# A change to a kernel

A Trainium2 kernel in Tile. Each change is traced through the code before it is run; then its result is given, and at the end why.

## The inputs

From the reference program:

~~~python
D_MODEL = 1024
BATCH = 1
SEQ = 512
DEPTH = 4
DEC_BATCH = 8
DEC_SEQ = 4
PAST_LEN = 4096
PAGE_SIZE = 128
N_MIXERS = 4
N_POOL_L = (DEPTH + 3) // 4
N_CONV_L = (DEPTH + 2) // 4
N_GM_L = (DEPTH + 1) // 4
N_SC_L = DEPTH // 4
POOL_WINDOWS = (2, 4, 8, 16)
N_POOL_GROUPS = len(POOL_WINDOWS)
POOL_GROUP = D_MODEL // N_POOL_GROUPS
POOL_BUF = max(POOL_WINDOWS) - 1
CONV_WIDTH = 31
D_CONV = D_MODEL
CONV_BUF = CONV_WIDTH - 1
CHUNK = 128
D_GM = D_MODEL
N_GM_GROUPS = 4
GM_GROUP = D_GM // N_GM_GROUPS
SC_WIDTH = 3
SC_BUF = SC_WIDTH - 1
D_FF = -(-8 * D_MODEL // (3 * 256)) * 256
EPS = 1e-6
kernel_name = 'hybrid_pool_conv_gmlp_shortconv_decode_step'
_drawn_inputs = setup_inputs
def setup_inputs(seed: int = 0) -> dict:
    key = jax.random.key(seed)
    ks = iter(jax.random.split(key, 40))
    f32 = jnp.float32
    def nrm(shape, scale):
        return jax.random.normal(next(ks), shape, f32) * scale
    def gain(shape):
        return 1.0 + nrm(shape, 0.1)
    D = D_MODEL
    return {
        'x_prompt': nrm((BATCH, SEQ, D), 1.0),
        'x_sample': nrm((DEC_BATCH, DEC_SEQ, D), 1.0),
        'state_pool': nrm((N_POOL_L, DEC_BATCH, POOL_BUF, D), 1.0),
        'state_conv': nrm((N_CONV_L, DEC_BATCH, CONV_BUF, D_CONV), 0.5),
        'state_shortconv': nrm((N_SC_L, DEC_BATCH, SC_BUF, D), 1.0),
        'norm_mix': gain((DEPTH, D)),
        'norm_ffn': gain((DEPTH, D)),
        'norm_final': gain((D,)),
        'pool_w': nrm((N_POOL_L, N_POOL_GROUPS, POOL_GROUP, POOL_GROUP), POOL_GROUP ** -0.5),
        'pool_scale': gain((N_POOL_L, D)),
        'conv_w_in': nrm((N_CONV_L, D, 2 * D_CONV), D ** -0.5),
        'conv_b_in': nrm((N_CONV_L, 2 * D_CONV), 0.02),
        'conv_dw': nrm((N_CONV_L, CONV_WIDTH, D_CONV), CONV_WIDTH ** -0.5),
        'conv_dw_b': nrm((N_CONV_L, D_CONV), 0.02),
        'conv_ln_g': gain((N_CONV_L, D_CONV)),
        'conv_ln_b': nrm((N_CONV_L, D_CONV), 0.02),
        'conv_w_out': nrm((N_CONV_L, D_CONV, D), D_CONV ** -0.5),
        'gm_w_in': nrm((N_GM_L, D, 2 * D_GM), D ** -0.5),
        'gm_ln_g': gain((N_GM_L, D_GM)),
        'gm_ln_b': nrm((N_GM_L, D_GM), 0.02),
        'gm_w_s': nrm((N_GM_L, N_GM_GROUPS, CHUNK, CHUNK), CHUNK ** -0.5),
        'gm_b_s': gain((N_GM_L, N_GM_GROUPS, CHUNK)),
        'gm_w_out': nrm((N_GM_L, D_GM, D), D_GM ** -0.5),
        'sc_w_in': nrm((N_SC_L, D, 3 * D), D ** -0.5),
        'sc_conv': nrm((N_SC_L, SC_WIDTH, D), SC_WIDTH ** -0.5),
        'sc_w_out': nrm((N_SC_L, D, D), D ** -0.5),
        'ffn_w_in': nrm((DEPTH, D, 2 * D_FF), D ** -0.5),
        'ffn_w_out': nrm((DEPTH, D_FF, D), D_FF ** -0.5),
    }
def setup_inputs(seed=0):
    import zlib
    import numpy as np
    out = dict(_drawn_inputs(seed))
    spreads = {}
    factors = {'conv_b_in': 2.752, 'conv_ln_b': 4.567, 'gm_ln_b': 2.86}
    for name, (base, spread) in spreads.items():
        noise = np.random.default_rng([zlib.crc32(name.encode()), seed]).standard_normal(out[name].shape)
        drawn = base * np.exp(spread * noise) if base else spread * noise
        out[name] = __import__('jax').numpy.asarray(drawn.astype(out[name].dtype))
    for name, factor in factors.items():
        out[name] = (out[name] * factor).astype(out[name].dtype)
    return out
~~~

## The kernel

This version passes the check below. Parts that the changes do not touch are left out, as marked.

~~~python
from contextlib import ExitStack
import concourse.bass as bass
import concourse.tile as tile
from concourse import mybir
from concourse._compat import with_exitstack
from concourse.masks import make_identity
F32 = mybir.dt.float32
F32R = mybir.dt.float32r
I32 = mybir.dt.int32
AF = mybir.ActivationFunctionType
ALU = mybir.AluOpType
PSUM = bass.MemoryType.PSUM
P = 128
D = 1024
NC = D // P
SEQ = 512
DB, DS = 8, 4
NS = DB * DS
DFF = 2816
NF = DFF // P
HF = NF // 2
DEPTH = 4
EPS = 1e-6
RSQ = -3.0 / 16
WIN = (2, 4, 8, 16)
PB, CB, SB = 15, 30, 2
CW, SW = 31, 3
CH = 128
NG = 4
JOINT = ((0, 6), (6, 12), (12, 17), (17, 22))
LEAD = 4
HP = SEQ // 2
HW = (HP, HP + NS)
HO = (0, HP)
NT = SEQ + NS
TW = HP + NS
ST = NT // 2
SX = ST - HP
C_MIX = 0
C_FFN = C_MIX + DEPTH * NC
C_FIN = C_FFN + DEPTH * NC
C_PSC = C_FIN + NC
C_CB = C_PSC + NC
C_DW = C_CB + 2 * NC
C_DWB = C_DW + CW * NC
C_LNG = C_DWB + NC
C_LNB = C_LNG + NC
C_SC = C_LNB + NC
N_COL = C_SC + SW * NC
PM = {
# ... lines 51 to 53 left out
PM_A = 1088
PM_COLS = 1536
# ... lines 56 to 63 left out
):
    nc = tc.nc
    A, B = 0, 1
    cp = ctx.enter_context(tc.tile_pool(name="cp", bufs=1))
    ap = ctx.enter_context(tc.tile_pool(name="ap", bufs=NBUF))
    wp = ctx.enter_context(tc.tile_pool(name="wp", bufs=1))
    sp = ctx.enter_context(tc.tile_pool(name="sp", bufs=1))
    pp = ctx.enter_context(tc.tile_pool(name="pp", bufs=8, space=PSUM))
# ... lines 72 to 74 left out
        def __init__(self, eng, size, per, fixed, least=0.0):
            self.eng, self.size, self.per, self.fixed, self.t = eng, size, per, fixed, 0.0
            self.least = least
        def __getattr__(self, name):
            fn = getattr(self.eng, name)
            if "dma" in name:
                return fn
            def call(*a, **k):
                n = 1
                for d in self.size(a, k).shape[1:]:
                    n *= d
                self.t += max(self.fixed + n * self.per + FIX.get(name, 0.0), self.least)
                return fn(*a, **k)
            return call
    def operand(a, k):
        for key in ("in_", "in0", "out"):
            if key in k:
                return k[key]
        return a[1] if len(a) > 1 and hasattr(a[1], "shape") else a[0]
# ... lines 94 to 96 left out
    def T(name, dt=F32):
        return ap.tile([P, TW], dt, tag="A", name=name)
    def PS(name):
        return pp.tile([P, 512], F32, tag="ps", name=name)
    def b3(v, n=DB):
        return v.rearrange("p (b l) -> p b l", b=n)
    x = [cp.tile([P, NC, HW[h]], F32, tag=f"x{h}", name=f"x{h}") for h in (A, B)]
    colsT = cp.tile([P, N_COL], F32, tag="par", name="colsT")
    cpre = cp.tile([P, NC, CB], F32, tag="cpre", name="cpre")
    ones = cp.tile([P, P], F32, tag="ones", name="ones")
    ident = cp.tile([P, P], F32, tag="ident", name="ident")
# ... lines 108 to 110 left out
    def col(i):
        return colsT[:, i : i + 1]
    class Step:
        def __init__(self, loads, mm, evac, flush=False, fill=None):
            self.loads, self.mm, self.evac = loads, mm, evac
            self.flush, self.fill = flush, fill
    class Load:
        first = True
        def __init__(self, src, n, name, share=0, sum=False):
            self.src, self.n, self.name, self.share, self.sum = src, n, name, share, sum
            self.raw = self.hi = self.lo = None
            self.raws = [self]
        def dma(self):
            self.raw = wp.tile([P, 1024], F32, tag="raw", name=f"raw_{self.name}", bufs=NRAW)[:, : self.n]
            nc.sync.dma_start(self.raw, self.src)
        def high(self):
            self.hi = wp.tile([P, 1024], F32R, tag="hi", name=f"hi_{self.name}", bufs=AHI + 1)[:, : self.n]
            act.copy(self.hi, self.raw)
        def low(self):
            n, raw = self.n, self.raw
            if self.sum:
                self.lo = wp.tile([P, 1024], F32R, tag="lo", name=f"lo_{self.name}", bufs=ALO + 1)[:, :n]
# ... lines 133 to 140 left out
            self.lo = wp.tile([P, 1024], F32R, tag="lo", name=f"lo_{self.name}", bufs=ALO + 1)[:, :n]
# ... lines 142 to 145 left out
        def tiles(self):
            for k in range(self.n // P):
                s = slice(k * P, (k + 1) * P)
                yield self.hi[:, s], self.lo[:, s]
    class Pair:
        def __init__(self, src, name):
            self.name = name
            self.src = [src[:, i] for i in range(2)]
            self.raws = [Load(v, 1024, f"{name}_{i}") for i, v in enumerate(self.src)]
            self.s = {}
            self.ops = {k: Operand(self, k) for _, k, _ in SEVEN}
            self.ops["a11"].raws = self.raws[:1]
            self.ops["s1"].raws = self.raws[1:]
        def plain(self, k):
            i, h = int(k[1]) - 1, int(k[2]) - 1
            s = slice(512 * h, 512 * (h + 1))
            return self.raws[i].raw[:, s], self.src[i][:, s]
    class Operand:
        n = 512
        sums = {"s1": ("a21", "a22", 1), "s2": ("s1", "a11", 0), "s3": ("a11", "a21", 0), "s4": ("a12", "s2", 0)}
        def __init__(self, pair, k):
            self.pair, self.k, self.name = pair, k, f"{pair.name}_{k}"
            self.raws, self.first, self.other = [], True, None
        def value(self, k):
            return self.pair.s[k] if k in self.sums else self.pair.plain(k)[0]
        def half(self, tag, bufs):
            if self.first:
                t = wp.tile([P, 1024], F32R, tag=tag, name=f"{tag}_{self.name}", bufs=bufs)
                setattr(self, f"t{tag}", t)
                return t[:, :512]
            return getattr(self.other, f"t{tag}")[:, 512:]
        def high(self):
            k = self.k
            if k in self.sums:
                a, b, plus = self.sums[k]
                s = wp.tile([P, 512], F32, tag="ss", name=f"ss_{self.name}", bufs=NSS)
                (dve.tensor_add if plus else dve.tensor_sub)(s, self.value(a), self.value(b))
                self.pair.s[k] = s
            self.hi = self.half("hi", AHI + 1)
            act.copy(self.hi, self.value(k))
        def low(self):
            self.lo = self.half("lo", ALO + 1)
            if self.k in SUMMED:
                act.activation(self.lo, self.hi.bitcast(F32), AF.Copy, scale=-1.0)
                nc.gpsimd.dma_start(self.lo, self.pair.plain(self.k)[1], accum_op=ALU.add)
                return
            dve.tensor_sub(self.lo, self.value(self.k), self.hi.bitcast(F32))
        def tiles(self):
            for k in range(4):
                s = slice(k * P, (k + 1) * P)
                yield self.hi[:, s], self.lo[:, s]
    class Stream:
        def __init__(self):
            self.steps, self.loads = [], []
            self.raws, self.slot = [], -1
            self.nd = self.nh = self.nl = 0
            self.pending, self.side, self.jobs, self.draining = [], [], [], False
            self.held, self.fill = False, None
        def add(self, loads, mm, evac, flush=False, fill=None):
            for l in loads:
                if l not in self.loads[-6:]:
                    last = self.loads[-1] if self.loads else None
                    if isinstance(l, Operand) and isinstance(last, Operand) and last.first:
                        l.first, l.other = False, last
                    self.slot += l.first
                    l.slot = self.slot
                    self.loads.append(l)
                    self.raws += l.raws
                    l.need = len(self.raws)
            self.steps.append(Step(loads, mm, evac, flush, fill))
        def do(self, fn):
            self.steps.append(fn)
        def job(self, gen):
            self.jobs.append(gen)
        def background(self, until):
            while self.jobs and dve.t < until:
                try:
                    self.held = next(self.jobs[0]) is None
                    if self.held:
                        return
                except StopIteration:
                    self.jobs.pop(0)
        def middle(self):
            if self.held and self.fill is not None:
                self.background(pe.t - MARGIN[self.fill])
        def drain(self):
            self.draining = True
            while self.jobs:
                for _ in self.jobs.pop(0):
                    pass
            self.draining = False
        def advance(self):
            self.pending = [g for g in self.pending if next(g, self) is not self]
        def settled(self):
            self.draining = True
            while self.side:
                self.side = [g for g in self.side if next(g, self) is not self]
            self.draining = False
        def fetch(self, cur):
            at = self.loads[cur].slot if cur >= 0 else -1
            def within(i, ahead):
                return i < len(self.loads) and self.loads[i].slot <= at + ahead
            while within(self.nl, ALO) or within(self.nh, AHI):
                if self.nl < self.nh and within(self.nl, ALO):
                    self.low()
                else:
                    self.high()
            self.bring()
        def bring(self):
            done = self.loads[self.nl].need - 1 if self.nl < len(self.loads) else len(self.raws)
            while self.nd < min(done + NRAW, len(self.raws)):
                self.raws[self.nd].dma()
                self.nd += 1
        def high(self):
            self.bring()
            l = self.loads[self.nh]
            while self.nd < l.need:
                self.raws[self.nd].dma()
                self.nd += 1
            l.high()
            self.nh += 1
        def low(self):
            self.loads[self.nl].low()
            self.nl += 1
        def run(self):
            cur = -1
            for st in self.steps:
                if not isinstance(st, Step):
                    st()
                    continue
                if st.loads:
                    cur = max(cur, self.loads.index(st.loads[0]))
                dve.t, pool.t = max(dve.t, pe.t), max(pool.t, pe.t)
                self.fetch(cur)
                if st.flush:
                    while self.pending:
                        self.advance()
                self.fill = st.fill
                ps = st.mm([t for l in st.loads for t in l.tiles()])
                self.advance()
                self.pending.append(st.evac(ps))
                self.side = [g for g in self.side if next(g, self) is not self]
                if st.fill is not None:
                    self.background(pe.t - MARGIN[st.fill])
            while self.pending:
                self.advance()
    S = Stream()
    xg = {}
    def settle(most=9):
        t = max(dve.t, pool.t) + SETTLE
        while pe.t < t and most and not S.draining:
            most -= 1
            yield None
    def reached():
        t = pe.t
        while dve.t < t and not S.draining:
            yield None
    def mm(wt, acts, halves, name, ps=None, end=True):
        first = ps is None
        ps = ps or {h: PS(f"ps_{name}_{h}") for h in halves}
        last = len(wt) - 1 if end else -1
        for k, (hi, lo) in enumerate(wt):
            for i, (w, part) in enumerate(((hi, 0), (hi, 1), (lo, 0))):
                for h in halves:
                    pe.matmul(
                        ps[h][:, : HW[h]],
                        w,
                        acts[h][k][part][:, : HW[h]],
                        start=(first and k == 0 and i == 0),
                        stop=(k == last and i == 2),
                    )
            if k in (len(wt) // 3, 2 * len(wt) // 3):
                S.middle()
        return ps
    def mm_pair(wts, acts, halves, name):
        pss = [{h: PS(f"ps_{name}_{i}_{h}") for h in halves} for i in range(2)]
        n = len(wts[0])
        for k in range(n + 1):
            todo = [(k, 0, 0), (k, 1, 0)] if k < n else []
            todo += [(k - 1, 0, 1)] if k else []
            for wt, ps in zip(wts, pss):
                for kk, w, part in todo:
                    for h in halves:
                        pe.matmul(
                            ps[h][:, : HW[h]], wt[kk][w], acts[h][kk][part][:, : HW[h]],
                            start=(kk == 0 and w == 0 and part == 0), stop=(part == 1 and kk == n - 1),
                        )
        return pss
    def both(*gens):
        gens = list(gens)
        while gens:
            gens = [g for g in gens if next(g, S) is not S]
            if gens:
                yield
    def rsqrt_(ms, wv, tv, twin=None):
        wp, tp = twin or (wv, tv)
        def copied(dst, src):
            if twin:
                dve.tensor_copy(dst, src)
        dve.tensor_scalar(tv.bitcast(I32), ms.bitcast(I32), 1, None, op0=ALU.logical_shift_right)
        dve.tensor_scalar(wv.bitcast(I32), tv.bitcast(I32), -1, 0x5F3759DF, op0=ALU.mult, op1=ALU.add)
        copied(wp, wv)
        dve.tensor_mul(tp, wv, wp)
        dve.tensor_mul(tp, tp, ms)
        dve.scalar_tensor_tensor(wp, tp, -3.0, wv, op0=ALU.add, op1=ALU.mult)
        copied(wv, wp)
        dve.scalar_tensor_tensor(tp, wp, 0.25, wv, op0=ALU.mult, op1=ALU.mult)
        dve.tensor_mul(tp, tp, ms)
        copied(tv, tp)
        dve.scalar_tensor_tensor(tp, tp, -10.0 / 3, tv, op0=ALU.add, op1=ALU.mult)
        dve.scalar_tensor_tensor(wv, tp, 5.0, wv, op0=ALU.add, op1=ALU.mult)
    def scaled(out, r):
        act.activation(out, r, AF.Copy, scale=RSQ)
    def token_rsqrt(acc, halves, name, lag, mid=(None,)):
        bl = [b for b in range(5) if blocks[b][0] in halves]
        b0, b1 = bl[0], bl[-1] + 1
        ps = PS(f"st_{name}")
        ms, rs, tv = (sp.tile([P, 5], F32, tag=f"n{n}", name=f"{n}_{name}", bufs=2) for n in ("ms", "ri", "rt"))
        twin = (ps[:, 8 + b0 : 8 + b1], ps[:, 16 + b0 : 16 + b1]) if len(halves) == 1 else None
        if B in halves:
            dve.memset(ms[:, 4:5], 1.0)
        for b in bl:
            h, o, n = blocks[b]
            ts = acc[h] if isinstance(acc[h], list) else [acc[h]]
            for i, t in enumerate(ts):
                pe.matmul(
                    ps[:n, b : b + 1], t[:, o : o + n], ones[:, :1], start=(i == 0), stop=(i + 1 == len(ts))
                )
        yield from mid
        for rows, c0, c1 in ((P, b0, min(b1, 4)), (NS, 4, b1)):
            if c1 > c0:
                dve.tensor_scalar(
                    ms[:rows, c0:c1], ps[:rows, c0:c1], 1.0 / D, EPS, op0=ALU.mult, op1=ALU.add
                )
        rsqrt_(*(t[:, b0:b1] for t in (ms, rs, tv)), twin)
        yield from lag
        out = {}
        for h in halves:
            out[h] = PS(f"rp_{name}_{h}")
            for b in bl:
                hb, o, n = blocks[b]
                if hb == h:
                    pe.matmul(
                        out[h][:, o : o + n], rs[:n, b : b + 1].to_broadcast([n, P]), ident[:n, :n],
                        start=True, stop=True,
                    )
        return out
    class Norm:
        def __init__(self, gcol, name, pre=()):
            self.g, self.name, self.pre = gcol, name, pre
            self.acc = [None, None]
            self.hs = [[None] * NC, [None] * NC]
            self.r = [None, None]
            self.sq = {}
        def square(self, h, c):
            w = HW[h]
            q = self.sq[h, c] = T(f"sq_{self.name}_{h}_{c}")
            act.activation(q[:, :w], x[h][:, c, :], AF.Square)
        def add_square(self, h, c, eng):
            w = HW[h]
            q = self.sq.pop((h, c))
            if c == 0:
                self.acc[h] = q
            elif eng is None:
                self.acc[h] = [self.acc[h], q]
            else:
                eng.tensor_add(self.acc[h][:, :w], self.acc[h][:, :w], q[:, :w])
        def hi(self, h, c):
            t = T(f"hH_{self.name}_{h}_{c}", F32R)
            act.activation(t[:, : HW[h]], x[h][:, c, :], AF.Identity, scale=col(self.g + c))
            self.hs[h][c] = (t, None)
        def lo(self, h, c):
            w = HW[h]
            hi = self.hs[h][c][0]
            t = T(f"hL_{self.name}_{h}_{c}", F32R)
            dve.scalar_tensor_tensor(
                t[:, :w], x[h][:, c, :], col(self.g + c), hi[:, :w].bitcast(F32),
                op0=ALU.mult, op1=ALU.subtract,
            )
            self.hs[h][c] = (hi, t)
        def prepare(self, h, eng):
            w, nm = HW[h], f"{self.name}_{h}"
            yield
            out = yield from token_rsqrt(self.acc, (h,), nm, settle(RLAG))
            r = out[h]
            yield
            for c in range(0, NC, 2):
                vs = []
                for i in (c, c + 1):
                    v = T(f"hn_{nm}_{i}")[:, :w]
                    dve.scalar_tensor_tensor(
                        v, x[h][:, i, :], gains[:, self.g + i : self.g + i + 1], r[:, :w],
                        op0=ALU.mult, op1=ALU.mult,
                    )
                    self.hs[h][i] = split(v, w, f"h_{nm}_{i}")
# ... lines 441 to 444 left out
        def factor(self, halves):
            nm = self.name + "".join(map(str, halves))
            if len(halves) == 1:
                yield
            out = yield from token_rsqrt(self.acc, halves, nm, settle(RLAG) if len(halves) == 1 else ())
            for h, ps in out.items():
                self.r[h] = T(f"r_{nm}_{h}")
                scaled(self.r[h][:, : HW[h]], ps[:, : HW[h]])
        def first(self, ps, halves):
            if halves[0] in self.pre:
                return ps
            S.pending.append(self.factor(halves))
            return ps
        def wait(self, halves):
            while any(h not in self.pre and self.r[h] is None for h in halves):
                yield
    def feed(n, hcs, eng):
# ... lines 462 to 478 left out
    def split(src, w, name):
        hi = T(f"H_{name}", F32R)
        lo = T(f"L_{name}", F32R)
        act.copy(hi[:, :w], src)
        return hi, lo
    def split_lo(parts, src, w, eng):
        hi, lo = parts
        eng.tensor_sub(lo[:, :w], src, hi[:, :w].bitcast(F32))
    def add_x(ps, h, c):
        w = HW[h]
        dve.tensor_add(x[h][:, c, :], ps[:, :w], x[h][:, c, :])
    def cols_of(src, name, share, sum=False):
        return [Load(src[:, i], 1024, f"{name}_{i}", share, sum) for i in range(2)]
    def operands(n, st):
        while n.r[B] is None:
            yield None
        def part(name):
            return T(f"{name}_{n.name}")[:, :ST]
        for c in range(NC // 2):
            if c == NC // 2 - 1:
                while not st["led"]:
                    yield None
            b = {}
# ... lines 502 to 526 left out
    def seven(pairs, st, out):
        def product(k, wt, name):
            ps = PS(name)
            for i, (hi, lo) in enumerate(wt):
                xh, xl = st[k][i]
                for m, (w, v) in enumerate(((hi, xh), (hi, xl), (lo, xh))):
                    pe.matmul(ps[:, :ST], w, v[:, :ST], start=(i == 0 and m == 0), stop=(i == 3 and m == 2))
            return ps
        def add(pair, k, ps, other):
            t = pair.s[k] = T(f"{k}_{pair.name}")
            dve.tensor_add(t[:, :ST], ps[:, :ST], pair.s[other][:, :ST])
            return t
# ... lines 539 to 558 left out
        for pair in pairs:
            for k, left, right in SEVEN:
                S.add([pair.ops[left]], lambda wt, p=pair, k=k, r=right: product(r, wt, f"{k}_{p.name}"),
                      lambda ps, p=pair, k=k: evac(p, k, ps), flush=(pair is pairs[0] and k == "p1"))
    def ffn(layer, n, nxt, halves=(0, 1), rel=False, fill=None, tail=0, free=False, phases=((0, HF), (HF, NF))):
        eng = pool if rel else dve
        hn = "".join(map(str, halves))
        joint = phases is JOINT
        st = {"led": False}
        for pi, (j0, j1) in enumerate(phases):
            K = j1 - j0
            final_phase = pi + 1 == len(phases)
            acts = [[None] * K, [None] * K]
            sil = {}
            def late(end):
                return fill + int(end) if fill is not None else None
            def go(j, ps):
                return n.first(ps, halves) if j == 0 else ps
            def gate_evac(ps, j):
                yield from n.wait(halves)
                for h in halves:
                    w = HW[h]
                    t = sil[j, h] = T(f"t_{layer}_{j}_{h}")
                    if h in n.pre:
                        act.activation(t[:, :w], ps[h][:, :w], AF.Silu)
                        continue
                    dve.tensor_mul(t[:, :w], ps[h][:, :w], n.r[h][:, :w])
                    act.activation(t[:, :w], t[:, :w], AF.Silu)
                yield
            def up_evac(ps, j, acts, j0):
                yield from n.wait(halves)
                q = {}
                for h in halves:
                    w = HW[h]
                    q[h] = ps[h] if len(halves) == 1 and h in n.pre else T(f"q_{layer}_{j}_{h}")
                    f = sil[j, h] if h in n.pre else n.r[h]
                    dve.tensor_mul(q[h][:, :w], ps[h][:, :w], f[:, :w])
                for h in halves:
                    w = HW[h]
                    t = sil.pop((j, h))
                    if h not in n.pre:
                        dve.tensor_mul(q[h][:, :w], q[h][:, :w], t[:, :w])
                    acts[h][j - j0] = split(q[h][:, :w], w, f"p_{layer}_{j}_{h}")
# ... lines 602 to 621 left out
            lead = range(j0, j1)
            if joint:
                lead = range(j0, max(j0, min(j1, LEAD)))
            for j in lead:
                lg, lu = cols_of(w_fin[layer, j], f"fi{layer}_{j}_{hn}", bool(rel), joint)
                if j == 0 and len(halves) in PAIRS:
                    S.add([lg, lu], lambda wt: go(0, mm_pair((wt[:NC], wt[NC:]), n.hs, halves, f"gu{layer}")),
                          lambda ps, acts=acts: both(gate_evac(ps[0], 0), up_evac(ps[1], 0, acts, 0)),
                          flush=True, fill=late(False))
                    continue
                S.add([lg], lambda wt, j=j: go(j, mm(wt, n.hs, halves, f"g{layer}_{j}")),
                      lambda ps, j=j: gate_evac(ps, j), flush=(j == j0), fill=late(j > j1 - 3))
                S.add([lu], lambda wt, j=j: mm(wt, n.hs, halves, f"u{layer}_{j}"),
                      lambda ps, j=j, acts=acts, j0=j0: up_evac(ps, j, acts, j0), fill=late(j > j1 - 3))
                if joint and j == 0:
                    S.do(lambda: S.job(operands(n, st)))
            if joint:
                if pi == 0:
                    S.do(lambda: st.update(led=True))
                    S.do(S.drain)
                pairs = [Pair(w_fin[layer, j], f"w{layer}_{j}") for j in range(lead.stop, j1)]
                for j, p in zip(range(lead.stop, j1), pairs):
                    p.j = j
                seven(pairs, st, lambda p, k, t, acts=acts, j0=j0: seven_out(p, k, t, acts, j0))
            def out_evac(ps, m, hs, last):
                for h in hs:
                    add_x(ps[h], h, m)
                if last and layer + 1 < DEPTH:
                    yield from feed(nxt, [(h, m) for h in hs], eng)
                elif last:
                    for h in hs:
                        nxt.square(h, m)
                        nxt.add_square(h, m, dve if m < NC - 1 else None)
                        gained(h, m)
                        if m == NC - 1:
                            S.pending.append(final(h))
                yield
            ks = (j0 + (K + 1) // 2, j1)
            lds = []
            for m in range(NC):
                src = w_fout[layer, m]
                nm = f"fo{layer}_{pi}_{m}_{hn}"
                cut = ((j0, ks[0]), ks)
                if joint and not (final_phase and m >= NC - tail):
                    cut = ((j0, j1),)
                lds.append([
                    Load(src[:, a * P : b * P], (b - a) * P, f"{nm}_{a}", bool(rel)) for a, b in cut
                ])
            seq = [(m, halves) for m in range(NC)]
            if final_phase and tail:
                seq = [(m, halves) for m in range(NC - tail)]
                seq += [(m, (h,)) for h in halves for m in range(NC - tail, NC)]
            for i, (m, hs) in enumerate(seq):
                if len(hs) == 1 and tail and hs[0] == B:
                    part = {}
                    def piece(wt, m, i0, part=part):
                        part["ps"] = mm(wt, {B: acts[B][i0:]}, (B,), f"o{layer}_{pi}_{m}", part.get("ps"), i0 > 0)
                        return part["ps"]
                    S.add(lds[m][:1], lambda wt, m=m, piece=piece: piece(wt, m, 0), lambda ps: iter(()))
                    S.add(lds[m][1:], lambda wt, m=m, piece=piece: piece(wt, m, (K + 1) // 2),
                          lambda ps, m=m, hs=hs: out_evac(ps, m, hs, True))
                    continue
                S.add(lds[m],
                      lambda wt, m=m, hs=hs, acts=acts: mm(wt, acts, hs, f"o{layer}_{pi}_{m}"),
                      lambda ps, m=m, hs=hs, last=final_phase: out_evac(ps, m, hs, last),
                      flush=(i == 0), fill=late(m > NC - 3 and not free))
    def out_proj(src, acts, n, name, halves=(0, 1), rel=False, fill=None, between=None):
        hn = "".join(map(str, halves))
        eng = pool if rel else dve
        def evac(ps, m):
            for h in halves:
                add_x(ps[h], h, m)
            yield from feed(n, [(h, m) for h in halves], eng)
        for q in range(NC // 2):
            ls = cols_of(src[q], f"{name}_{q}_{hn}", bool(rel))
            for i, l in enumerate(ls):
                m = 2 * q + i
                S.add([l], lambda wt, m=m: mm(wt, acts, halves, f"{name}_{m}"),
                      lambda ps, m=m: evac(ps, m), flush=(m == 0), fill=fill)
                if between:
                    between(m)
    consts = cp.tile([P, PM_COLS], F32, tag="consts", name="pm")
    def pm(g, kind):
        o, n, _ = PM[kind]
        return consts[:, o + g * n : o + (g + 1) * n]
    def q4(t):
        return [t[:, 256 * g : 256 * (g + 1)] for g in range(NG)]
    ht = []
    t = wp.tile([P, 1024], F32, tag="hi", name="ht_0", bufs=AHI + 1)
    ht += [q4(t), [T(f"ht_1_{g}") for g in range(NG)]]
    nc.sync.dma_start(t[:, :512], xt[0][:, :512])
    act.dma_start(t[:, 512:], xt[0][:, 512:])
    for g in range(NG):
        (act if g % 2 else nc.sync).dma_start(ht[1][g][:, :256], q4(xt[1])[g])
    gB = []
    nc.sync.dma_start(consts[:, :PM_A], pmc[:, :PM_A])
    act.dma_start(colsT, par)
    gains = cp.tile([P, C_FIN], F32, tag="gains", name="gains")
    wpool = [Load(w_pool[:, i], 1024, f"pool{i}") for i in range(2)]
    wps = {}
    for l in wpool:
        l.dma()
    nc.sync.dma_start(x[A], xA)
    warm = PS("warm")
    for i in range(WARM):
        pe.matmul(warm[:, :P], ones, ones, start=True, stop=True)
    act.activation(gains, colsT[:, :C_FIN], AF.Copy, scale=RSQ)
    spin = T("spin")
    act.activation(spin[:, :P], ones, AF.Silu)
    nf0 = Norm(C_FFN, "f0", pre=(B,))
    def pool_half(h):
        w = HW[h]
        bl = [b for b in range(5) if blocks[b][0] == h]
        nb = len(bl)
        mv = sp.tile([P, nb, 2], F32, tag=f"pmv{h}", name=f"pmv{h}")
        dve.memset(mv, 1.0)
        for i, b in enumerate(bl):
            n = blocks[b][2]
            st = sp.tile([P, NG, 6], F32, tag=f"pst{b}", name=f"pst{b}")
# ... lines 741 to 744 left out
        ms = sp.tile([P, nb], F32, tag=f"pms{h}", name=f"pms{h}")
        dve.tensor_mul(ms, mv[:, :, 0], mv[:, :, 0])
        dve.scalar_tensor_tensor(ms, ms, EPS, mv[:, :, 1], op0=ALU.add, op1=ALU.add)
        wv, tv = (sp.tile([P, nb], F32, tag=f"p{n}{h}", name=f"p{n}{h}") for n in ("ri", "rt"))
        rs = wv
        rsqrt_(ms, wv, tv)
        if h == B:
            dve.tensor_scalar(rs, rs, RSQ, None, op0=ALU.mult)
        yield 2.5
        for g in range(NG):
            for i, b in enumerate(bl):
                n = blocks[b][2]
                v = ht[b][g][:n, :256]
                if h == A:
                    dve.tensor_scalar(v, v, rs[:n, i : i + 1], RSQ, op0=ALU.mult, op1=ALU.mult)
                    continue
                if i == 0:
                    w1 = ht[1][g][:, :256]
                    pool.tensor_mul(w1, w1, gB[g][:, :256])
                dve.scalar_tensor_tensor(
                    v, v, rs[:n, i : i + 1], gB[g][:n, :256], op0=ALU.mult, op1=ALU.mult
                )
                gs = slice(256 * g, 256 * (g + 1))
# ... lines 768 to 773 left out
        def means(c):
# ... lines 775 to 777 left out
            for b in bl:
                _, o, n = blocks[b]
                if n == P:
                    mms.append((ht[b], P, o, P, pm(g, "first" if b == 0 else "same"), True))
                    if b > 0:
                        mms.append((ht[b - 1], P, o, 16, pm(g, "prev"), False))
                else:
                    mms.append((ht[b], NS, o, NS, pm(g, "new")[:NS], True))
                    mms.append((stt, DB * PB, o, NS, pm(g, "state")[: DB * PB], False))
            for i, (t, k, o, n, rhs, start) in enumerate(mms):
                pe.matmul(
                    pd[:, o : o + n], t[g][:k, (c % 2) * P : (c % 2 + 1) * P], rhs,
                    start=start, stop=(i + 1 == len(mms) or mms[i + 1][5]),
                )
            return pd
        def dsplit(c, pd):
            if h == A:
                hi, lo = dact[c] = T(f"H_d_{h}_{c}", F32R), T(f"L_d_{h}_{c}", F32R)
                g = col(C_MIX + c)
                act.activation(hi[:, :w], pd[:, :w], AF.Identity, scale=g)
                dve.scalar_tensor_tensor(
                    lo[:, :w], pd[:, :w], g, hi[:, :w].bitcast(F32), op0=ALU.mult, op1=ALU.subtract
                )
                return
            dact[c] = split(pd[:, :w], w, f"d_{h}_{c}")
            split_lo(dact[c], pd[:, :w], w, dve)
        def project(c):
            g = c // 2
            s = slice((c % 2) * P, (c % 2 + 1) * P)
            wt = [[t[:, s] for t in wps[g, k]] for k in range(2)]
            return mm(wt, {h: dact[2 * g : 2 * g + 2]}, (h,), f"pw_{c}")[h]
        def residual(c, ps):
            dve.scalar_tensor_tensor(
                x[h][:, c, :], ps[:, :w], col(C_PSC + c), x[h][:, c, :], op0=ALU.mult, op1=ALU.add
            )
        for c in range(0, NC, 2):
# ... lines 814 to 816 left out
            for i in range(2):
                dsplit(c + i, pds[i])
                if h == A:
                    v = wpool[g // 2].raw[:, (g % 2) * 512 + i * 256 : (g % 2) * 512 + (i + 1) * 256]
                    wps[g, i] = split(v, 256, f"wp_{g}_{i}")
                    split_lo(wps[g, i], v, 256, pool)
                yield 0.5
        if h == A:
# ... lines 825 to 878 left out
    at = len(S.steps) + 1 + B_LOAD
    n1 = Norm(C_MIX + NC, "n1", pre=(B,))
    ffn(0, nf0, n1, (A,), fill=0)
# ... lines 882 to 887 left out
    LS = CB + DS
    def conv_in(h, fill):
        w = HW[h]
        sig, exts = {}, {}
        def gate_evac(ps, c):
            yield from n1.wait((h,))
            t = sig[c] = T(f"ct_{h}_{c}")
            src = ps[h]
            if h not in n1.pre:
                dve.tensor_mul(t[:, :w], ps[h][:, :w], n1.r[h][:, :w])
                src = t
            act.activation(t[:, :w], src[:, :w], AF.Sigmoid, bias=col(C_CB + NC + c))
            yield
        def a_mm(wt, c):
            e = ext[h][c] = T(f"ce_{h}_{c}")
            if h == A:
                pool.memset(e[:, :CB], 0.0)
            else:
                pool.tensor_copy(e[:, :CB], cpre[:, c, :])
            if wt:
                return mm(wt, n1.hs, (h,), f"ca_{c}")
        def gate_mm(wt, c, ps=None):
            if h == B:
                for cc in ((0, 1) if c == 0 else (c + 1,)):
                    if cc < NC:
                        exts[cc] = T(f"cs_{cc}")
                        nc.sync.dma_start(exts[cc][:, : DB * LS], st_conv[cc])
            ps = ps or mm(wt, n1.hs, (h,), f"cg_{c}")
            return n1.first(ps, (h,)) if c == 0 else ps
        def a_evac(ps, c):
            yield from n1.wait((h,))
            e = ext[h][c]
            t = sig.pop(c)
# ... lines 921 to 943 left out
        def pair_mm(wt):
            pss = mm_pair((wt[:NC], wt[NC:]), n1.hs, (h,), "cga")
            a_mm(None, 0)
            gate_mm(None, 0, pss[0])
            return pss
# ... lines 949 to 959 left out
    def windows(ev, t):
        v = ev[:, :, t : t + CW]
        p, b, k = v.ap
        return bass.AP(tensor=v.tensor, offset=v.offset, ap=[p, [1, 2], b, k])
# ... lines 964 to 997 left out
        def gather():
            if c == 0:
                accm[h] = T(f"cm_{h}")
                act.copy(accm[h][:, :w], cc[:, :w])
            else:
                pool.tensor_add(accm[h][:, :w], accm[h][:, :w], cc[:, :w])
# ... lines 1004 to 1042 left out
    ffn(0, nf0, n1, (B,), rel=True, fill=0)
# ... lines 1044 to 1048 left out
    ffn(1, nf1, n2, (A,), rel=True, fill=2, free=True)
# ... lines 1050 to 1053 left out
    def gm_consts():
        k = cp.tile([P, PM_COLS], F32, tag="consts", name="gk")
# ... lines 1056 to 1076 left out
    bst = [sp.tile([P, NG, 6], F32, tag=f"bst{b}", name=f"bst{b}") for b in range(5)]
# ... lines 1078 to 1080 left out
    def gm_mm(wt, m):
        ps = mm(wt, n2.hs, (A, B), f"gv_{m}")
        return n2.first(ps, (A, B)) if m == 0 else ps
    def gm_evac(ps, m):
        yield from n2.wait((A, B))
        for h in (A, B):
            w = HW[h]
# ... lines 1088 to 1116 left out
    def gm_norm():
        mv = sp.tile([P, 5, 2], F32, tag="mv", name="mv")
# ... lines 1119 to 1121 left out
        ms = sp.tile([P, 5], F32, tag="gms", name="gms")
        dve.tensor_scalar(ms, mv[:, :, 1], EPS, None, op0=ALU.add)
        wv, tv = (sp.tile([P, 5], F32, tag=f"g{n}", name=f"g{n}") for n in ("ri", "rt"))
        rs = wv
        rsqrt_(ms, wv, tv)
        dve.tensor_scalar(rs, rs, RSQ, None, op0=ALU.mult)
        yield 3.0
        for g in range(NG):
            for b, (h, o, n) in enumerate(blocks):
# ... lines 1131 to 1137 left out
                else:
                    dve.scalar_tensor_tensor(v, v, mu, lg, op0=ALU.subtract, op1=ALU.mult)
                    dve.scalar_tensor_tensor(v, v, r, lb, op0=ALU.mult, op1=ALU.add)
                if b == 3:
                    nc.sync.dma_start(o_vp[:, g * 256 : (g + 1) * 256], v)
# ... lines 1143 to 1146 left out
    def normed_to(g):
        S.draining = True
        while g not in normed:
            next(S.jobs[0], None)
        S.draining = False
    def mix_mm(c, h):
        g = c // 2
        pmx = PS(f"mix_{c}_{h}")
        for b, (hb, o, n) in enumerate(blocks):
            if hb == h:
                pe.matmul(
                    pmx[:, o : o + n], vT[b][g][:n, (c % 2) * P : (c % 2 + 1) * P],
                    gk["ws"][:, g, :] if n == P else gk["wss"][:, g, :], start=True, stop=True,
                )
        return pmx
# ... lines 1162 to 1176 left out
    def mix_evacs(pss, hs, c):
        ys = {h: mix_evac(pss[h], c, h) for h in hs}
        yield
        for h in hs:
            split_lo(gact[h][c], ys[h][:, : HW[h]], HW[h], dve)
    def mix_step(c, hs=(0, 1)):
        S.add([], lambda wt: {h: mix_mm(c, h) for h in hs}, lambda ps: mix_evacs(ps, hs, c), flush=False)
    nf2 = Norm(C_FFN + 2 * NC, "f2")
    for q in range(NC):
        for i, l in enumerate(cols_of(w_gin[q], f"gi{q}", 0)):
            m = 2 * q + i
            S.add([l], lambda wt, m=m: gm_mm(wt, m),
                  lambda ps, m=m: gm_evac(ps, m), flush=(m == 0), fill=0)
            for c in GM_A.get(m, ()):
                S.do(lambda g=c // 2: normed_to(g))
# ... lines 1192 to 1196 left out
    def mix_b(m):
        for c in GM_B.get(16 + m, ()):
            mix_step(c, (B,))
    out_proj(w_gout, gact, nf2, "go", (A,), rel=True, between=mix_b)
    out_proj(w_gout, gact, nf2, "go", (B,))
    n3 = Norm(C_MIX + 3 * NC, "n3")
    ffn(2, nf2, n3, fill=1, phases=JOINT)
    r2 = [None, None]
    sext = [[None] * NC, [None] * NC]
# ... lines 1206 to 1210 left out
    def cg_evac(ps, c):
        yield from n3.wait((A, B))
        for h in (A, B):
            w = HW[h]
            if c == 0:
                r2[h] = T(f"r2_{h}")
                dve.tensor_mul(r2[h][:, :w], n3.r[h][:, :w], n3.r[h][:, :w])
            t = sgate[h] = T(f"st_{h}_{c}")
            dve.tensor_mul(t[:, :w], ps[h][:, :w], r2[h][:, :w])
        yield
    def xv_mm(wt, c):
        for h in (A, B):
            e = sext[h][c] = T(f"se_{h}_{c}")
            if h == A:
                pool.memset(e[:, :SB], 0.0)
        return mm(wt, n3.hs, (A, B), f"sx_{c}")
    def cg_mm(wt, c):
        for cc in ((0, 1) if c == 0 else (c + 1,)):
            if cc < NC:
                sexs[cc] = T(f"ss_{cc}")
                nc.sync.dma_start(sexs[cc][:, : DB * LS3], st_sc[cc])
        ps = mm(wt, n3.hs, (A, B), f"sc_{c}")
        return n3.first(ps, (A, B)) if c == 0 else ps
    def taps3(out, view, c):
        dve.tensor_scalar(out, view(0), col(C_SC + c), None, op0=ALU.mult)
        for k in range(1, SW):
            dve.scalar_tensor_tensor(
                out, view(k), col(C_SC + k * NC + c), out, op0=ALU.mult, op1=ALU.add
            )
    def xv_evac(ps, c):
        yield from n3.wait((A, B))
        for h in (A, B):
            dve.tensor_mul(sext[h][c][:, SB : SB + HP], ps[h][:, :HP], sgate[h][:, :HP])
        w = HW[B]
        ev = b3(sexs[c][:, : DB * LS3])
        dve.tensor_mul(ev[:, :, SB:], b3(ps[B][:, HP:w]), b3(sgate[B][:, HP:w]))
        pool.tensor_copy(sext[B][c][:, :SB], sext[A][c][:, HP : HP + SB])
        nc.sync.dma_start(o_sp[:, c, :], sext[B][c][:, HP : HP + SB])
        nc.sync.dma_start(o_ss[:, c], ev[:, :, DS:])
        yield
        for h in (A, B):
            y = sconv[h][c] = T(f"sy_{h}_{c}")
            taps3(y[:, :HP], lambda k: sext[h][c][:, k : k + HP], c)
        taps3(b3(y[:, HP:w]), lambda k: ev[:, :, k : k + DS], c)
    def bg_evac(ps, c):
        ts = {}
        for h in (A, B):
            w = HW[h]
            t = ts[h] = T(f"sg_{h}_{c}")
            dve.tensor_mul(t[:, :w], ps[h][:, :w], n3.r[h][:, :w])
        for h in (A, B):
            w = HW[h]
            t = ts[h]
            dve.tensor_mul(t[:, :w], t[:, :w], sconv[h][c][:, :w])
            sact[h][c] = split(t[:, :w], w, f"sy_{h}_{c}")
        yield
        for h in (A, B):
            split_lo(sact[h][c], ts[h][:, : HW[h]], HW[h], dve)
    for c in range(NC):
        lc, lx = cols_of(w_sin[c], f"si{c}", 0)
        S.add([lc], lambda wt, c=c: cg_mm(wt, c),
              lambda ps, c=c: cg_evac(ps, c), flush=(c == 0))
        S.add([lx], lambda wt, c=c: xv_mm(wt, c), lambda ps, c=c: xv_evac(ps, c))
        if c % 2 == 1:
            for i, l in enumerate(cols_of(w_sin[NC + c // 2], f"sb{c}", 0)):
                S.add([l], lambda wt, cb=c - 1 + i: mm(wt, n3.hs, (A, B), f"sbg_{cb}"),
                      lambda ps, cb=c - 1 + i: bg_evac(ps, cb))
    nf3 = Norm(C_FFN + 3 * NC, "f3")
    out_proj(w_sout, sact, nf3, "so")
    nl = Norm(C_FIN, "nl")
    ffn(3, nf3, nl, fill=1, tail=2, phases=JOINT)
    def gained(h, m):
        t = xg[h, m] = T(f"xg_{h}_{m}")
        act.activation(t[:, : HW[h]], x[h][:, m, :], AF.Identity, scale=col(C_FIN + m))
    def final(h):
        w = HW[h]
        out = yield from token_rsqrt(nl.acc, (h,), f"nl_{h}", [None])
        if h == A:
            r = T(f"r_nl_{h}")
            scaled(r[:, :w], out[h][:, :w])
        for c in range(NC):
            y = T(f"y_{h}_{c}")
            if h == A:
                pool.tensor_mul(y[:, :w], xg[h, c][:, :w], r[:, :w])
            else:
                dve.scalar_tensor_tensor(
                    y[:, :w], xg[h, c][:, :w], RSQ, out[h][:, :w], op0=ALU.mult, op1=ALU.mult
                )
            q = act if h == B and c % 2 == 0 else nc.sync
            q.dma_start(o_y[c, :, HO[h] : HO[h] + w], y[:, :w])
    S.run()
NRAW, AHI, ALO, NSS = 4, 4, 3, 4
SEVEN = (
    ("p1", "a11", "b11"), ("p2", "a12", "b21"), ("p5", "s1", "t1"), ("p6", "s2", "t2"),
    ("p7", "s3", "t3"), ("p3", "s4", "b22"), ("p4", "a22", "t4"),
)
SUMMED = ("a11", "a12", "a22")
FIRST = (
    ("W", (0,)), ("x", (0, 1)), ("w", (0,)), ("W", (1,)), ("x", (2, 3, 4, 5)), ("w", (1,)), ("lo", (0,)),
    ("x", (6, 7)), ("lo", (1, 2, 3, 4, 5, 6, 7)), ("W", (2,)), ("w", (2,)),
)
PAIRS = (1,)
LN_POOL = (0, 2)
GM_A = {11: (0, 1), 12: (2, 3), 13: (4,), 14: (5, 6), 15: (7,)}
GM_B = {14: (0,), 15: (1,), 16: (2,), 17: (3,), 18: (4,), 19: (5,), 20: (6,), 21: (7,)}
FIX = {"scalar_tensor_tensor": 0.065}
LEAST = 0.2
B_LOAD = 3
WARM = 20
NBUF = 104
MARGIN = (-1.0, 0.5, -1.0, 0.5, -1.0, 0.5)
BIAS = 0.0
SETTLE = 3.0
RLAG = 2
LO_LAG = 4.0
_OUTS = [
    (NC, P, NT), (PB, D), (DB, PB - DS, D), (NS, D), (P, NC, CB), (P, NC, DB, CB),
    (CH, D), (NS, D), (P, NC, SB), (P, NC, DB, SB),
]
def _pool_matrix():
    import numpy as np
    out = np.zeros((P, PM_COLS), np.float32)
    s, t = np.arange(P)[:, None], np.arange(P)[None, :]
    for g, win in enumerate(WIN):
        same = ((s <= t) & (t - s < win)) / win - (s == t)
        first = ((s <= t) & (t - s < win)) / np.minimum(win, t + 1) - (s == t)
        prev = (t + P - s < win) / win
        b, e = s // DS, t // DS
        new = ((b == e) & (s <= t) & (t - s < win)) / win - (s == t)
        state = ((s // PB == e) & (t % DS + PB - s % PB < win)) / win
        for name, m in (("same", same), ("first", first), ("prev", prev), ("new", new), ("state", state)):
            o, n, rows = PM[name]
            out[:rows, o + g * n : o + (g + 1) * n] = m[:rows, :n]
    return out
def _layout(i):
# ... lines 1346 to 1350 left out
    def cols(m):
        m = m.reshape(-1, NC, P)
        return m.transpose(2, 0, 1).reshape(P, -1)
# ... lines 1354 to 1361 left out
    def state(s, n):
        s = np.concatenate([s[0], np.zeros((DB, DS, D), s.dtype)], 1)
        return c(s.transpose(2, 0, 1).reshape(NC, P, DB * (n + DS)))
    def units(w, order):
        M = w.shape[1]
        t = w.reshape(NC, P, M // P, P)[:, :, order, :]
        t = t.reshape(NC, P, len(order) // 2, 2, P)
        return c(t.transpose(2, 1, 3, 0, 4).reshape(len(order) // 2, P, 2, 1024))
    pair = lambda n: [k * n + j for j in range(n) for k in range(2)]
    w_pool = a["pool_w"][0].reshape(NG, 2, P, 256).transpose(2, 0, 1, 3).reshape(P, 2, 1024)
# ... lines 1372 to 1393 left out
def kernel(**inputs):
    import numpy as np
    import concourse.bacc as _bacc
    import concourse.tile as _tile
    from concourse import mybir as _mybir
    from concourse.bass_utils import run_bass_kernel_spmd as _run
    laid = _layout(inputs)
    nc = _bacc.Bacc("TRN2", target_bir_lowering=False, num_devices=1)
    arrays, args = {}, []
    for name, v in laid.items():
        arrays[f"in_{name}"] = v
        args.append(nc.dram_tensor(f"in_{name}", v.shape, _mybir.dt.from_np(v.dtype), kind="ExternalInput").ap())
    for i, shape in enumerate(_OUTS):
        args.append(nc.dram_tensor(f"out_{i}", shape, F32, kind="ExternalOutput").ap())
    with _tile.TileContext(nc) as tc:
        trunk_kernel(tc, *args)
    r = _run(nc, [arrays], core_ids=[0])
    y, pp, ps, psn, cp, cs, vp, vs, sp, ss = (r.results[0][f"out_{i}"] for i in range(len(_OUTS)))
    y = y.reshape(D, NT).T
    c = np.ascontiguousarray
    def pst(t):
        return c(t.transpose(2, 1, 0).reshape(1, 1, -1, D))
    def sst(t):
        return c(t.transpose(2, 3, 1, 0).reshape(1, DB, -1, D))
# ... lines 1418 to 1422 left out
~~~

## The check

Each version is built for the chip and then run in the instruction-level simulator with its race detector on. The run must end, and the outputs must be finite and agree with the reference within bounds. A version can fail by a data race, a semaphore race, a deadlock, NaN or inf, wrong values, a read of memory that it has not written, or a refusal by the build. The simulator fills memory that was never written with NaN and refuses most reads of bytes that still belong to an earlier tile. Tile gives a tile its slot at its first write; tiles of one tag take their slots in the order in which the code first writes them, while other ready work may be reordered; a deadlock over slots is found when the kernel is built.

## Change 1, to the kernel above

~~~diff
--- before.py
+++ after.py
@@ -342,8 +342,7 @@
         def copied(dst, src):
             if twin:
                 dve.tensor_copy(dst, src)
-        dve.tensor_scalar(tv.bitcast(I32), ms.bitcast(I32), 1, None, op0=ALU.logical_shift_right)
-        dve.tensor_scalar(wv.bitcast(I32), tv.bitcast(I32), -1, 0x5F3759DF, op0=ALU.mult, op1=ALU.add)
+        dve.tensor_scalar(wv.bitcast(I32), ms.bitcast(I32), -0.5, float(0x5F3759DF), op0=ALU.mult, op1=ALU.add)
         copied(wp, wv)
         dve.tensor_mul(tp, wv, wp)
         dve.tensor_mul(tp, tp, ms)
@@ -356,12 +355,12 @@
         dve.scalar_tensor_tensor(wv, tp, 5.0, wv, op0=ALU.add, op1=ALU.mult)
     def scaled(out, r):
         act.activation(out, r, AF.Copy, scale=RSQ)
-    def token_rsqrt(acc, halves, name, lag, mid=(None,)):
+    def token_rsqrt(acc, halves, name, lag, mid=(None,), alone=False):
         bl = [b for b in range(5) if blocks[b][0] in halves]
         b0, b1 = bl[0], bl[-1] + 1
         ps = PS(f"st_{name}")
         ms, rs, tv = (sp.tile([P, 5], F32, tag=f"n{n}", name=f"{n}_{name}", bufs=2) for n in ("ms", "ri", "rt"))
-        twin = (ps[:, 8 + b0 : 8 + b1], ps[:, 16 + b0 : 16 + b1]) if len(halves) == 1 else None
+        twin = (ps[:, 8 + b0 : 8 + b1], ps[:, 16 + b0 : 16 + b1]) if len(halves) == 1 and not alone else None
         if B in halves:
             dve.memset(ms[:, 4:5], 1.0)
         for b in bl:
@@ -662,7 +661,7 @@
                 src = w_fout[layer, m]
                 nm = f"fo{layer}_{pi}_{m}_{hn}"
                 cut = ((j0, ks[0]), ks)
-                if joint and not (final_phase and m >= NC - tail):
+                if joint:
                     cut = ((j0, j1),)
                 lds.append([
                     Load(src[:, a * P : b * P], (b - a) * P, f"{nm}_{a}", bool(rel)) for a, b in cut
@@ -677,8 +676,9 @@
                     def piece(wt, m, i0, part=part):
                         part["ps"] = mm(wt, {B: acts[B][i0:]}, (B,), f"o{layer}_{pi}_{m}", part.get("ps"), i0 > 0)
                         return part["ps"]
-                    S.add(lds[m][:1], lambda wt, m=m, piece=piece: piece(wt, m, 0), lambda ps: iter(()))
-                    S.add(lds[m][1:], lambda wt, m=m, piece=piece: piece(wt, m, (K + 1) // 2),
+                    k1 = (K + 1) // 2
+                    S.add(lds[m], lambda wt, m=m, piece=piece: piece(wt[:k1], m, 0), lambda ps: iter(()))
+                    S.add(lds[m], lambda wt, m=m, piece=piece: piece(wt[k1:], m, k1),
                           lambda ps, m=m, hs=hs: out_evac(ps, m, hs, True))
                     continue
                 S.add(lds[m],
@@ -1278,26 +1278,30 @@
     nf3 = Norm(C_FFN + 3 * NC, "f3")
     out_proj(w_sout, sact, nf3, "so")
     nl = Norm(C_FIN, "nl")
-    ffn(3, nf3, nl, fill=1, tail=2, phases=JOINT)
+    ffn(3, nf3, nl, fill=1, tail=3, phases=JOINT)
     def gained(h, m):
         t = xg[h, m] = T(f"xg_{h}_{m}")
         act.activation(t[:, : HW[h]], x[h][:, m, :], AF.Identity, scale=col(C_FIN + m))
     def final(h):
         w = HW[h]
-        out = yield from token_rsqrt(nl.acc, (h,), f"nl_{h}", [None])
+        out = yield from token_rsqrt(nl.acc, (h,), f"nl_{h}", [None] * (2 - h), alone=True)
+        r = out[h][:, :w]
         if h == A:
-            r = T(f"r_nl_{h}")
-            scaled(r[:, :w], out[h][:, :w])
+            yield
+            yield
+        else:
+            rs = T(f"r_nl_{h}")[:, :w]
+            scaled(rs, r)
         for c in range(NC):
-            y = T(f"y_{h}_{c}")
-            if h == A:
-                pool.tensor_mul(y[:, :w], xg[h, c][:, :w], r[:, :w])
+            y = T(f"y_{h}_{c}")[:, :w]
+            if h == B and c >= NC - 2:
+                pool.tensor_mul(y, xg[h, c][:, :w], rs)
             else:
-                dve.scalar_tensor_tensor(
-                    y[:, :w], xg[h, c][:, :w], RSQ, out[h][:, :w], op0=ALU.mult, op1=ALU.mult
-                )
+                dve.scalar_tensor_tensor(y, xg[h, c][:, :w], RSQ, r, op0=ALU.mult, op1=ALU.mult)
             q = act if h == B and c % 2 == 0 else nc.sync
-            q.dma_start(o_y[c, :, HO[h] : HO[h] + w], y[:, :w])
+            q.dma_start(o_y[c, :, HO[h] : HO[h] + w], y)
+            if h == A and c == NC // 2 - 1:
+                yield
     S.run()
 NRAW, AHI, ALO, NSS = 4, 4, 3, 4
 SEVEN = (
~~~

### Trace

1. The diff, in order.
- `rsqrt_`: the shift and the multiply-add become one `tensor_scalar` on the int32 views of `ms` and `wv`, with float immediates. `tv` loses its first write.
- `token_rsqrt`: a new `alone` flag sets `twin` to None, so no statistics scratch lies in PSUM.
- `ffn`: each joint output load is a single `Load` (tags raw, hi, lo).
- B tail pieces: both steps take the same load and slice `wt` at `k1`.
- Last `ffn` gets `tail=3`; `final` gets new lags, new yields, no `r_nl` tile for A and one for B, and B's columns 6 and 7 go to `pool`.

2. The seed of `rsqrt_`. The old pair gave `-(i >> 1) + 0x5F3759DF`; the new line gives `-0.5*i + 0x5F3759DF`. Does a fractional or rounded value spoil it? The Trainium skill states that VectorE computes in fp32 with integers converted, and that an immediate is fp32. For ms = 1.0, i = 0x3F800000 = 1065353216, half is 532676608, and the result is about 1.065e9. Its fp32 spacing is 64, so the error is on the order of 64 out of 2^23 mantissa units, about 1e-5. The seed's own error is some percent and is removed by the polynomial steps. The old second line was rounded in the same arithmetic. Both operands lie in SBUF and are int32 with 4-byte alignment.

3. `tv` after the removal. Who writes it before a read? Without a twin, `tp` is `tv`, and `dve.tensor_mul(tp, wv, wp)` writes it before `tensor_mul(tp, tp, ms)` reads it. With a twin, `copied(tv, tp)` writes `tv` before `scalar_tensor_tensor(tp, tp, -10.0 / 3, tv, ...)`. The PSUM `wp` gets its value from `copied(wp, wv)`. Each VectorE instruction has at most one PSUM tensor input: `tp*ms`, `tp` with `wv`, `wp` with `wv`, and `tp` with `tv` each pair PSUM with SBUF. `pool_half` and `gm_norm` call with three arguments and take the first form.

4. `alone=True` in `final`. Then `wp` is `wv` and `tp` is `tv`, the operations that are in place are so element for element, and `copied` does nothing. For B, `ms[:, 4:5]` is set to 1 and columns 2 to 4 are then written as before, so `rsqrt_` reads no unwritten row. `ps` is then read only by the two `tensor_scalar` lines.

5. The single loads. The last joint phase is (17, 22), so K = 5 and n = 640, which fits the 1024 columns of raw, hi and lo. The middle of `low` is left out, but every m from 0 to 5 in the old final phase already built a `Load` of this size and these arguments. `tiles` yields 5 pairs.

6. Does `S.add` add a load twice? The order is A5, A6, A7, B5, B5, B6, B6, B7, B7. At the first B5 step the last six loads hold those of m = 2 to 7, so `l not in self.loads[-6:]` is false and nothing is appended. The same holds through B7. Thus the load list ends at m = 7.

7. Do hi and lo of m = 5, 6, 7 survive to the B steps? The lo tag has `ALO + 1` = 4 slots and hi has 5. At step A5 the slots fetched reach the last load, m = 7; no further hi or lo tile exists afterwards. Three live tiles fit in four slots, so no later first write waits for them. At B steps `cur` stays on m = 7 by `max(cur, ...)` and `fetch` has nothing left within range.

8. The pieces. `k1` is read late by the lambdas, like any free name. It is assigned only where `tail` is non-zero and `final_phase` holds, with K = 5, so it is 3. First piece: `wt[:3]` with `acts[B][0:]`, `start` at k = 0, i = 0, no stop since `end` is false. Second: `wt[3:]`, two pairs, with `acts[B][3:]`, `first` False, `stop` at k = 1, i = 2. Weight chunk 3 meets activation 3. `part` is bound per m through the default argument. All five chunks enter once, in the three products each.

9. Schedule of `final(A)`, by advances. B5a's advance runs A7's evacuation, which appends `final(A)` to the list being iterated; its statistics matmuls are issued there. B5b: `ms` and `rsqrt_`, then the first lag yield. B6a: the second lag yield. B6b: the `rp` matmuls, then the first plain yield. B7a: the second. B7b: columns 0 to 3, then the yield at c = 3. The closing loop runs columns 4 to 7, then B7's evacuation and `final(B)`. The statistic of A needs `x[A]` at m = 5, 6, 7, all evacuated by then; `acc[A]` is the list of two. `xg[A, c]` exists for all eight c.

10. PSUM slots. Is there a cycle from holding `rp_nl_A` over more steps? The order of first writes is m4A, m4B, A5, A6, A7, B5, stA, B6, rpA, B7, stB, rpB. While rpA is held, only B7 and stB, and finally rpB, are first written after it, in a pool of eight. B7 has A5 to A7's banks behind it, whose readers were issued earlier. The reads of rpA precede those of stB on VectorE and wait on nothing later on TensorE: they need only `rp` and `xg`. No wait points backwards.

11. Open groups. B5's group is unfinished while stA is written, and B6b ends before rpA. They are separate tiles, hence separate banks, so `start` in one clears no bits of another. Within stA each column's two matmuls close before the next column's start.

12. New operands in `final`. For A, `r` is `out[h][:, :256]`, covered by the two 128-column blocks; `scalar_tensor_tensor` takes `xg` from SBUF and `r` from PSUM, one PSUM input, legal. For B, `rs` is written by `scaled(rs, r)` before the two `pool.tensor_mul` calls. Those read only `xg` and `rs`, both SBUF; the skill says GpSimd cannot touch PSUM, and `r` never reaches it. ScalarE and VectorE both read rpB's bank; semaphores between engines on one tile's bank are Tile's to place. `rs` is unbound for A, but `h == B and c >= NC - 2` guards its use.

13. Values: A now gets `xg * RSQ * r`, formerly `xg * (RSQ * r)`; B's columns 6 and 7 the reverse. Same product up to rounding.

14. SBUF slots of tag A. From the first sq of the last phase to the end there are 16 sq, 16 xg, 16 y and one r, 49 tiles, beside 20 activations; `NBUF` is 104. The tile count is unchanged, since `r_nl_A` became `r_nl_B`. `y` as a sliced tile matches each DMA's width, 256 or 288.

15. Correction to step 1's wording on `tail=3`: B rows of m = 5 also move to the tail. Order in `add_square` stays m = 0 to 7 for each half, so c == 0 comes first and m = 7 makes the list. `late` for A5 gives 1, an index within `MARGIN`.

16. Weighing. No fault was found. The riskiest access is the second reading of the m = 5 to 7 weight tiles by the B pieces, closed by `l not in self.loads[-6:]` together with the four lo slots. The float seed on int32 data is next, closed by fp32 arithmetic. The forecast is that the version passes.

Verdict before the run: it passes the check (chance of passing: 90 in 100).

### Result

The version passed the check. It also gave the right result on a Trainium2 chip.

## Why change 1 passed

A near version deadlocked:

~~~text
DeadlockException: Deadlock detected!
Tile hi_fo3_3_7_01_20_27267 (needed by I-27268, InstTensorCopy from kernel.py::128) is waiting for a slot of tag 'hi' of pool 'wp' (bufs=5); all of that tag's slots are held by hi_fo3_3_5_01_17_27041, hi_fo3_3_5_01_20_27089, hi_fo3_3_6_01_17_27139, hi_fo3_3_6_01_20_27187, hi_fo3_3_7_01_17_27235.
Tile lo_fo3_3_7_01_17_27265 (needed by I-27266, InstTensorTensor from kernel.py::87) is waiting for a slot of tag 'lo' of pool 'wp' (bufs=4); all of that tag's slots are held by lo_fo3_3_5_01_17_27085, lo_fo3_3_5_01_20_27135, lo_fo3_3_6_01_17_27185, lo_fo3_3_6_01_20_27233.
[cut]
~~~

From that version to this one:

~~~diff
--- before.py
+++ after.py
@@ -662,5 +662,5 @@
                 nm = f"fo{layer}_{pi}_{m}_{hn}"
                 cut = ((j0, ks[0]), ks)
-                if joint and not (final_phase and m >= NC - tail):
+                if joint:
                     cut = ((j0, j1),)
                 lds.append([
@@ -677,6 +677,7 @@
                         part["ps"] = mm(wt, {B: acts[B][i0:]}, (B,), f"o{layer}_{pi}_{m}", part.get("ps"), i0 > 0)
                         return part["ps"]
-                    S.add(lds[m][:1], lambda wt, m=m, piece=piece: piece(wt, m, 0), lambda ps: iter(()))
-                    S.add(lds[m][1:], lambda wt, m=m, piece=piece: piece(wt, m, (K + 1) // 2),
+                    k1 = (K + 1) // 2
+                    S.add(lds[m], lambda wt, m=m, piece=piece: piece(wt[:k1], m, 0), lambda ps: iter(()))
+                    S.add(lds[m], lambda wt, m=m, piece=piece: piece(wt[k1:], m, k1),
                           lambda ps, m=m, hs=hs: out_evac(ps, m, hs, True))
                     continue
~~~

The easiest place to break is the tail: the A and B steps for m = 5, 6, 7 share weight tiles. Every tile first read by an A step must stay until its B step, and all B steps come after A7 in `seq`.

With `if joint:` each m is one `Load` of 640 columns, so three hi and three lo tiles must live together. The tags have `AHI + 1` = 5 and `ALO + 1` = 4 slots. `S.add(lds[m], ...)` is called twice per m for B, but `if l not in self.loads[-6:]` finds the load already listed, so nothing is converted again; the pieces split it by `wt[:k1]` and `wt[k1:]`.

The near version still cut each tail m in two: load names ending `_17` and `_20` (the message adds a number after them) for m = 5, 6, 7, six loads. Its message shows five hi tiles held while `hi_fo3_3_7_01_20_27267` waits, and four lo tiles held while `lo_fo3_3_7_01_17_27265` waits. The held tiles are likely kept by B's later reads, queued on TensorE behind A7, which needs the missing tiles; the message does not print that edge. With `tail=2` the cut gave four loads, which fit both tags.

The rule comes from the code's slot counts and the message: tiles kept across the A steps must not outnumber their tag's slots.

The trace in hindsight. The forecast was right. Steps 6 and 7 decided it: no load is added again, and three live tiles fit four lo and five hi slots. One small false count: step 4 says `ps` is read "only by the two `tensor_scalar` lines"; one such statement is printed, run once for A and twice for B. It does not affect the finding.

The result settles the open doubts on this input: the float seed on int32 views in step 2, and the held `rp` bank in step 10. Step 5 rested partly on the left-out middle of `low`, and step 4's block numbers on the left-out `blocks`.

To carry over. When more output columns are deferred to a second pass that rereads the same weight tiles, count the loads kept live across the first pass and compare with the smallest slot count of their tags, here 4 for lo and 5 for hi.
